# A change to a kernel

A Trainium2 kernel in Tile. Each change is traced through the code before it is run; then its result is given, and at the end why.

## The inputs

From the reference program:

~~~python
D_MODEL = 2048
BATCH = 1
SEQ = 256
DEPTH = 2
HEAD_DIM = 128
ROPE_THETA = 500000.0
ROPE_DIM = HEAD_DIM // 4
N_MEM = 256
X_HEADS = 4
MOBA_HEADS = 8
MOBA_BLOCK = 256
MOBA_TOPK = 3
MOBA_QCHUNK = 32
NSA_HEADS = 8
NSA_GROUPS = 2
NSA_CMP_LEN = 32
NSA_CMP_STRIDE = 16
NSA_SEL_LEN = 64
NSA_TOPK = 16
NSA_WINDOW = 512
NSA_QCHUNK = 64
WIN_QBLOCK = 128
RET_HEADS = 8
RET_DK = 256
RET_DV = 512
RET_CHUNK = 128
RET_THETA = 10000.0
D_FF = 5632
CONV_WIDTH = 3
N_EVEN = (DEPTH + 1) // 2
N_ODD = DEPTH // 2
RMS_EPS = 1e-6
NEG = -1e30
FORCE = 1e9
AB_SIZES = (MOBA_HEADS * HEAD_DIM,) * 3 + (NSA_HEADS * HEAD_DIM,) + (NSA_GROUPS * HEAD_DIM,) * 6 + (NSA_HEADS * 3,)
AB_COLS = sum(AB_SIZES)
C_SIZES = (RET_HEADS * RET_DK,) * 2 + (RET_HEADS * RET_DV,) * 2
C_COLS = sum(C_SIZES)
kernel_name = 'hybrid_moba_nsa_retention_convffn'
~~~

The reference program's inputs, by name, type and shape:

~~~text
x: float32 [1, 256, 2048]
mem: float32 [1, 256, 2048]
positions: int32 [1, 256]
norm_mix: float32 [2, 2048]
norm_cross: float32 [2, 2048]
norm_ffn: float32 [2, 2048]
norm_mem: float32 [2048]
norm_final: float32 [2048]
w_in_ab: float32 [1, 2048, 5656]
cmp_pe_k: float32 [1, 32, 128]
cmp_w1_k: float32 [1, 4096, 128]
cmp_w2_k: float32 [1, 128, 128]
cmp_pe_v: float32 [1, 32, 128]
cmp_w1_v: float32 [1, 4096, 128]
cmp_w2_v: float32 [1, 128, 128]
w_out_ab: float32 [1, 2048, 2048]
w_in_c: float32 [1, 2048, 12288]
ret_gn: float32 [1, 8, 512]
w_out_c: float32 [1, 4096, 2048]
w_q_x: float32 [2, 2048, 512]
w_kv_x: float32 [2, 2048, 1024]
w_o_x: float32 [2, 512, 2048]
w_up: float32 [2, 2048, 11264]
conv_w: float32 [2, 3, 11264]
conv_b: float32 [2, 11264]
w_down: float32 [2, 5632, 2048]
~~~

## The kernel

This version passes the check below.

~~~python
from contextlib import ExitStack
from collections import deque
from itertools import chain
import numpy as np
import concourse.bass as bass
import concourse.tile as tile
from concourse import mybir
from concourse._compat import with_exitstack
from concourse.masks import make_identity
F32 = mybir.dt.float32
F32R = mybir.dt.float32r
BF16 = mybir.dt.bfloat16
I32 = mybir.dt.int32
AF = mybir.ActivationFunctionType
ALU = mybir.AluOpType
AX = mybir.AxisListType
P = 128
S = 256
D = 2048
ND = D // P
EPS = 1e-6
NEG = -1e30
D_FF = 5632
NFF = D_FF // P
RET_HEADS = 8
FFN_CHUNKS = (6, 6, 8, 8, 8, 8)
MAGIC = 12582912.0
PI_IN = 3.1415925
def pieces(value, n, bits, top):
    out, rest, q = [], float(value), float(top)
    for _ in range(n):
        p = np.floor(rest / q) * q
        out.append(float(p))
        rest -= p
        q /= 2.0**bits
    out.append(float(np.float32(rest)))
    return out
@with_exitstack
def hybrid_kernel(ctx: ExitStack, tc: tile.TileContext, a, out):
    nc = tc.nc
    pe, act, dve, pool = nc.tensor, nc.scalar, nc.vector, nc.gpsimd
    sb = ctx.enter_context(tc.tile_pool(name="sb", bufs=1))
    ps = ctx.enter_context(tc.tile_pool(name="ps", bufs=1, space=bass.MemoryType.PSUM))
    count = [0]
    def new(shape, dt=F32, tag=None, bufs=1):
        count[0] += 1
        name = f"t{count[0]}"
        return sb.tile(shape, dt, name=name, tag=tag or name, bufs=bufs)
    def work(shape=(P, S), tag="w", bufs=12):
        return new(list(shape), F32, tag, bufs)
    def long():
        return new([P, 512], F32, "long", 9)
    def small(n):
        return new([P, n], F32, "small", 12)
    def acc_tile():
        count[0] += 1
        return ps.tile([P, 2, 512], F32, name=f"acc{count[0]}", tag="acc", bufs=2)
    def bank():
        count[0] += 1
        return ps.tile([P, 512], F32, name=f"bank{count[0]}", tag="bank", bufs=4)
    def slab_tile():
        return new([P, 2 * S], F32R, "xs", 32)
    ident = new([P, P])
    make_identity(nc, ident)
    ones = new([P, P])
    pool.memset(ones, 1.0)
    eps = new([P, 1])
    pool.memset(eps, EPS)
    ident_bf = new([P, P], BF16)
    def raw_tile():
        return new([P, 1024], F32, "raw", 4)
    class Tokens:
        def __init__(self, name, squares):
            self.src, self.parts, self.sq = a[name][0], {}, None
            if squares:
                self.sq = small(8)
        def load(self, i):
            for t in range(2):
                p = self.parts[t, i] = long()
                nc.sync.dma_start(p, self.src[t * P : (t + 1) * P, i * 512 : (i + 1) * 512])
        def slab(self, s):
            b = bank()
            for t in range(2):
                pe.transpose(b[:, t * P : (t + 1) * P], self.parts[t, s // 4][:, s % 4 * P : (s % 4 + 1) * P], ident)
            return b[:, 0:S]
        def squares(self, i):
            for t in range(2):
                junk = new([P, 512], F32, "p", 7)
                c = 4 * t + i
                act.activation(junk, self.parts[t, i], AF.Square, accum_out=self.sq[:, c : c + 1])
        def rms(self):
            v = small(2)
            dve.tensor_reduce(v, self.sq.rearrange("p (t i) -> p t i", t=2), axis=AX.X, op=ALU.add)
            return rsqrt_of(v, D)
    gains = {}
    def load_gains(key, srcs, eng=pool):
        n = sum(r for _, r in srcs)
        rows = work((P, P))
        r0 = 0
        for ap, r in srcs:
            eng.dma_start(rows[r0 : r0 + r, :], ap)
            r0 += r
        b = bank()
        pe.transpose(b[:, 0:n], rows[0:n, :], ident[0:n, 0:n])
        gains[key] = new([P, n])
        dve.tensor_copy(gains[key], b[:, 0:n])
    def per_slab(ap):
        return ap.rearrange("(s p) -> s p", p=P)
    class Norm:
        def __init__(self):
            self.acc = None
        def add(self, h):
            if self.acc is None:
                self.acc = new([P, S], F32, "nacc", 2)
                act.activation(self.acc, h, AF.Square)
            else:
                sq = work()
                act.activation(sq, h, AF.Square)
                dve.tensor_add(self.acc, self.acc, sq)
        def row(self):
            self.c = rsqrt_col(self.acc, D)
            self.r = new([P, S], F32, "rstd", 2)
            act.activation(self.r, on_rows(self.c), AF.Copy)
            return self.r
    def rsqrt_col(sums, n):
        b = bank()
        for t in range(2):
            pe.matmul(b[:, t : t + 1], sums[:, t * P : (t + 1) * P], ones[:, 0:1], start=True, stop=True)
        return rsqrt_of(b[:, 0:2], n)
    def rsqrt_of(sums, n):
        v = small(2)
        dve.tensor_scalar(v, sums, 1.0 / n, EPS, op0=ALU.mult, op1=ALU.add)
        i = new([P, 2], I32, "smalli", 4)
        dve.tensor_scalar(i, v.bitcast(I32), 1, None, op0=ALU.logical_shift_right)
        r = new([P, 2], I32, "rcol", 4)
        dve.tensor_scalar(r, i, -1.0, 1597463007.0, op0=ALU.mult, op1=ALU.add)
        r = r.bitcast(F32)
        dve.tensor_scalar_mul(v, v, -0.5)
        for _ in range(3):
            q = small(2)
            dve.tensor_mul(q, r, r)
            dve.tensor_mul(q, q, v)
            dve.scalar_tensor_tensor(r, q, 1.5, r, op0=ALU.add, op1=ALU.mult)
        return r
    def on_rows(col):
        b = bank()
        for t in range(2):
            pe.matmul(b[:, t * P : (t + 1) * P], col[:, t : t + 1].to_broadcast([P, P]), ident, start=True, stop=True)
        return b[:, 0:S]
    def xhat_hi(x, h, gcol):
        act.activation(x[:, 0:S], h, AF.Copy, scale=gcol)
    def xhat_lo(x, h, gcol):
        dve.scalar_tensor_tensor(x[:, S:], h, gcol, x[:, 0:S].bitcast(F32), op0=ALU.mult, op1=ALU.subtract)
    def xhat(h, gcol):
        x = slab_tile()
        xhat_hi(x, h, gcol)
        xhat_lo(x, h, gcol)
        return x
    def split(src):
        x = slab_tile()
        act.activation(x[:, 0:S], src, AF.Copy)
        dve.tensor_sub(x[:, S:], src, x[:, 0:S].bitcast(F32))
        return x
    def weights(w, s0, ns, c0, ncol):
        per = 1024 // ncol
        for r0 in range(0, ns, per):
            m = min(per, ns - r0)
            raw, hi, lo = raw_tile(), new([P, 1024], F32R, "whi", 4), new([P, 1024], F32R, "wlo", 4)
            row = (s0 + r0) * P
            nc.sync.dma_start(raw[:, 0 : m * ncol].rearrange("p (s c) -> p s c", c=ncol),
                              w[row : row + m * P, c0 : c0 + ncol].rearrange("(s p) c -> p s c", p=P))
            act.activation(hi[:, 0 : m * ncol], raw[:, 0 : m * ncol], AF.Copy)
            dve.tensor_sub(lo[:, 0 : m * ncol], raw[:, 0 : m * ncol], hi[:, 0 : m * ncol].bitcast(F32))
            for i in range(m):
                yield hi[:, i * ncol : (i + 1) * ncol], lo[:, i * ncol : (i + 1) * ncol]
    def product_b(w, xs, c0, evac, s0=0, n=2):
        run(product_b_steps(weights(w, s0, len(xs), c0, 2 * P), xs, evac), n=n)
    side = deque()
    def pump(n=2):
        for g in [side[i] for i in range(min(n, len(side)))]:
            if next(g, run) is run:
                side.remove(g)
    def run(*gens, n=2):
        gens = list(gens)
        while gens:
            for g in list(gens):
                if next(g, run) is run:
                    gens.remove(g)
                pump(n)
    def product_b_steps(ws, xs, evac, step=4, n=None):
        acc = acc_tile()
        n = n or len(xs)
        for k in range(n):
            hi, lo = next(ws)
            x = xs[k]
            for j in range(2):
                def hh(stop):
                    pe.matmul(acc[:, j, :], hi[:, j * P : (j + 1) * P], x, start=(k == 0), stop=stop)
                def lh():
                    pe.matmul(acc[:, j, 0:S], lo[:, j * P : (j + 1) * P], x[:, 0:S], start=False, stop=False)
                if k == n - 1:
                    lh()
                    hh(True)
                else:
                    hh(False)
                    lh()
            if k % step == step - 1 and k < n - 1:
                yield
        for j in range(2):
            evac(j, acc[:, j, :])
    def product_n(w, xs, c0, evac):
        b = bank()
        n = len(xs)
        ws = list(weights(w, 0, n, c0, 2 * P))
        for j in range(2):
            o, c = b[:, j * S : (j + 1) * S], slice(j * P, (j + 1) * P)
            for k, (hi, lo) in enumerate(ws):
                xh, xl = xs[k][:, 0:S], xs[k][:, S:]
                pe.matmul(o, hi[:, c], xh, start=(k == 0), stop=False)
                pe.matmul(o, hi[:, c], xl, start=False, stop=False)
                pe.matmul(o, lo[:, c], xh, start=False, stop=(k == n - 1))
        for j in range(2):
            evac(j, b[:, j * S : (j + 1) * S])
    def product_a(w, xs, c0, ncol, evac, n=2):
        run(product_a_steps(w, xs, c0, ncol, evac), n=n)
    def product_a_steps(w, xs, c0, ncol, evac):
        ws = weights(w, 0, len(xs), c0, ncol)
        acc = acc_tile()
        n = len(xs)
        for k in range(n):
            hi, lo = next(ws)
            for t in range(2):
                o = acc[:, t, 0:ncol]
                xh = xs[k][:, t * P : (t + 1) * P]
                xl = xs[k][:, S + t * P : S + (t + 1) * P]
                pe.matmul(o, xh, hi, start=(k == 0), stop=False)
                pe.matmul(o, xh, lo, start=False, stop=False)
                pe.matmul(o, xl, hi, start=False, stop=(k == n - 1))
            if (k + 1) % max(1, 1024 // ncol) == 0 and k < n - 1:
                yield
        for t in range(2):
            evac(t, acc[:, t, 0:ncol])
    def halves(acc):
        t = work()
        act.activation(t, acc[:, S:], AF.Copy)
        u = work()
        dve.tensor_add(u, acc[:, 0:S], t)
        return u
    def into(dst, acc, row):
        dve.tensor_mul(dst, halves(acc), row)
    hT = [new([P, S]) for _ in range(ND)]
    def feed(norm, xs, g):
        def f(s):
            xs.append(xhat(hT[s], g[:, s : s + 1]))
            norm.add(hT[s])
        return f
    x_in = Tokens("x", True)
    xs_mix = []
    held = [[], []]
    parts = [weights(a["w_in_ab"][0], 0, ND, 4096 + 256 * i, 256) for i in range(2)]
    ready = [deque(), deque()]
    first = [product_b_steps(iter(ready[i].popleft, None), xs_mix, lambda j, acc, i=i: held[i].append(halves(acc)), n=ND)
             for i in range(2)]
    engines = {mybir.EngineType.Activation, mybir.EngineType.DVE, mybir.EngineType.PE}
    with tc.manual_schedule(engines=engines):
        load_gains("mix", [(a["norm_mix"].rearrange("l (s p) -> (l s) p", p=P), 32)], nc.sync)
        for i in range(5):
            if i < 4:
                x_in.load(i)
                quad = range(4 * i, 4 * i + 4)
                for s in quad:
                    dve.tensor_copy(hT[s], x_in.slab(s))
                for s in quad:
                    xs_mix.append(slab_tile())
                    xhat_hi(xs_mix[s], hT[s], gains["mix"][:, s : s + 1])
                for s in quad:
                    xhat_lo(xs_mix[s], hT[s], gains["mix"][:, s : s + 1])
            if i > 0:
                for g in first:
                    next(g, None)
            if i < 4:
                for w, r in zip(parts, ready):
                    r.extend(next(w) for _ in range(4))
                x_in.squares(i)
        col = x_in.rms()
        row = new([P, S], F32, "rstd", 2)
        act.activation(row, on_rows(col), AF.Copy)
        kcv = [long().rearrange("p (g n) -> p g n", g=2) for _ in range(2)]
        for i in range(2):
            for j in range(2):
                dve.tensor_mul(kcv[i][:, j, :], held[i][j], row)
        load_gains("cross", [(a["norm_cross"].rearrange("l (s p) -> (l s) p", p=P), 32), (per_slab(a["norm_mem"]), 16)])
        load_gains("ffn", [(a["norm_ffn"].rearrange("l (s p) -> (l s) p", p=P), 32), (per_slab(a["norm_final"]), 16)])
        load_gains("misc", [(a["ret_gn"][0].rearrange("h (s p) -> (h s) p", p=P), 32), (a["cmp_pe_k"][0], 32),
                            (a["cmp_pe_v"][0], 32)])
        misc = gains["misc"]
        tri_f = work((P, P))
        pool.dma_start(tri_f, a["c_tri"])
        tri = new([P, P], BF16)
        dve.tensor_copy(tri, tri_f)
        dve.tensor_copy(ident_bf, ident)
        cmask = new([P, 2, 16])
        pool.dma_start(cmask, a["c_cmask"])
        conv = []
        for l in range(2):
            cp = new([P, 4, 88])
            for i in range(4):
                r = work((P, P))
                src = a["conv_w"][l, i] if i < 3 else a["conv_b"][l]
                pool.dma_start(r[0:88, :], src.rearrange("(j p) -> j p", p=P))
                b = bank()
                pe.transpose(b[:, 0:88], r[0:88, :], ident[0:88, 0:88])
                dve.tensor_copy(cp[:, i, :], b[:, 0:88])
            conv.append(cp)
    posi = new([P, S], I32, "w", 12)
    pool.dma_start(posi, a["positions"][0].partition_broadcast(P))
    posf = work()
    dve.tensor_copy(posf, posi)
    cst = new([P, 4])
    pool.dma_start(cst, a["c_cols"])
    ang = new([P, 512], F32, "p", 7)
    dve.tensor_scalar_mul(ang[:, 0:S], posf, cst[:, 0:1])
    dve.tensor_scalar_mul(ang[:, S:], posf, cst[:, 1:2])
    def reduce(x, period, parts):
        k = new([P, 512], F32, "p", 7)
        dve.tensor_scalar(k, x, 1.0 / period, MAGIC, op0=ALU.mult, op1=ALU.add)
        dve.tensor_scalar(k, k, MAGIC, None, op0=ALU.subtract)
        for c in parts:
            dve.scalar_tensor_tensor(x, k, -c, x, op0=ALU.mult, op1=ALU.add)
    two_pi = 2.0 * np.pi
    reduce(ang, two_pi * 4096, pieces(two_pi * 4096, 6, 7, 256.0))
    reduce(ang, two_pi, pieces(two_pi, 4, 7, 2.0**-4))
    ang_c = new([P, 512], F32, "p", 7)
    dve.tensor_scalar(ang_c, ang, np.pi / 2, -two_pi, op0=ALU.is_gt, op1=ALU.mult)
    dve.scalar_tensor_tensor(ang_c, ang, np.pi / 2, ang_c, op0=ALU.add, op1=ALU.add)
    sin_l, cos_l = [], []
    for src, dst in ((ang, sin_l), (ang_c, cos_l)):
        dve.tensor_scalar(src, src, PI_IN, -PI_IN, op0=ALU.min, op1=ALU.max)
        for half in (1, 0):
            t = new([P, S]) if half == 0 else new([P, S], F32, "k", 12)
            act.activation(t, src[:, half * S : half * S + S], AF.Sin)
            dst.append(t)
    def softmax(s, spans, scale=1.0, gate=None):
        p = new([P, 512], F32, "p", 7)
        nm, sm, r = small(2), small(2), small(2)
        for t, (c0, c1) in enumerate(spans):
            dve.tensor_reduce(nm[:, t : t + 1], s[:, c0:c1], axis=AX.X, op=ALU.max, negate=True)
        if scale != 1.0:
            dve.tensor_scalar_mul(nm, nm, scale)
        for t, (c0, c1) in enumerate(spans):
            act.activation(p[:, c0:c1], s[:, c0:c1], AF.Exp, bias=nm[:, t : t + 1], scale=scale,
                           accum_out=sm[:, t : t + 1])
        dve.reciprocal(r, sm)
        if gate is not None:
            dve.tensor_mul(r, r, gate)
        for t, (c0, c1) in enumerate(spans):
            dve.tensor_scalar_mul(p[:, c0:c1], p[:, c0:c1], r[:, t : t + 1])
        return p
    def transposed(p, blocks, width):
        b = bank()
        for i, (t, kb) in enumerate(blocks):
            c = t * width + kb * P
            pe.transpose(b[:, i * P : (i + 1) * P], p[:, c : c + P], ident)
        n = len(blocks) * P
        pt = new([P, 512], F32, "p", 7)
        act.activation(pt[:, 0:n], b[:, 0:n], AF.Copy)
        return pt
    CAUSAL = ((0, P), (P, 3 * P))
    def causal(q, k, gate=None):
        s = bank()
        pe.matmul(s[:, 0:P], q[:, 0:P], k[:, 0:P], start=True, stop=False)
        pe.matmul(s[:, 0:P], ident_bf, tri, start=False, stop=True)
        pe.matmul(s[:, P : 3 * P], q[:, P:], k, start=True, stop=False)
        pe.matmul(s[:, 2 * P : 3 * P], ident_bf, tri, start=False, stop=True)
        return softmax(s, CAUSAL, 1.0, gate)
    def causal_t(p):
        return transposed(p, [(0, 0), (0, 1), (0, 2)], 0)
    def pv(o, v, pt, c0, first=True, last=True):
        pe.matmul(o[:, 0:S], v[0][:, c0 : c0 + P], pt[:, 0:S], start=first, stop=False)
        pe.matmul(o[:, P:S], v[1][:, c0 : c0 + P], pt[:, S : 3 * P], start=False, stop=last)
    mem_rms = []
    def cross(l, xs, norm, head_done):
        row = norm.row()
        region = ExitStack()
        region.enter_context(tc.manual_schedule(engines={mybir.EngineType.PE}))
        scale = P**-0.5
        qt, kt = [], []
        def ev_q(j, acc):
            q = new([P, S], F32, "k", 12)
            into(q, acc, row)
            qt.append(q)
        mem = Tokens("mem", not mem_rms)
        xm = []
        def mem_steps():
            for i in range(4):
                mem.load(i)
            for i in range(4):
                for s in range(4 * i, 4 * i + 4):
                    xm.append(xhat(mem.slab(s), gains["cross"][:, 32 + s : 33 + s]))
                if not mem_rms:
                    mem.squares(i)
                yield
        side.append(mem_steps())
        product_b(a["w_q_x"][l], xs, 0, ev_q)
        product_b(a["w_q_x"][l], xs, 2 * P, ev_q)
        if not mem_rms:
            c, r = new([P, 2]), new([P, S])
            dve.tensor_copy(c, mem.rms())
            act.activation(r, on_rows(c), AF.Copy)
            mem_rms.extend((r, c))
        r_mem, c_mem = mem_rms
        def ev_k(j, acc):
            k = new([P, S], F32, "k", 12)
            into(k, acc, r_mem)
            kt.append(k)
        os, vs = [None] * 4, {}
        def head(h):
            yield
            s = bank()
            for t in range(2):
                pe.matmul(s[:, t * S : (t + 1) * S], qt[h][:, t * P : (t + 1) * P], kt[h], start=True, stop=True)
            p = softmax(s, ((0, S), (S, 2 * S)), scale)
            yield
            pt = transposed(p, [(t, kb) for kb in range(2) for t in range(2)], S)
            while h // 2 not in vs:
                yield
            v, c = vs[h // 2], h % 2 * P
            o = bank()
            for kb in range(2):
                pe.matmul(o[:, 0:S], v[:, kb, c : c + P], pt[:, kb * S : (kb + 1) * S], start=(kb == 0), stop=(kb == 1))
            os[h] = split(o[:, 0:S])
        for blk in range(2):
            product_b(a["w_kv_x"][l], xm, blk * 2 * P, ev_k, n=4)
            side.extend(head(2 * blk + i) for i in range(2))
        for blk in range(2):
            v = long().rearrange("p (t c) -> p t c", t=2)
            product_a(a["w_kv_x"][l], xm, 512 + blk * 2 * P, 2 * P,
                      lambda t, acc: act.activation(v[:, t, :], acc, AF.Copy, scale=c_mem[:, t : t + 1]), n=4)
            vs[blk] = v
        while side:
            pump(4)
        region.close()
        for blk in range(ND // 2):
            product_n(a["w_o_x"][l], os, blk * 2 * P, residual(2 * blk, head_done))
    def residual(s0, done=None):
        def ev(j, acc):
            h = hT[s0 + j]
            dve.tensor_add(h, h, acc[:, 0:S])
            if acc.shape[-1] > S:
                dve.tensor_add(h, h, acc[:, S:])
            if done is not None:
                done(s0 + j)
        return ev
    def out_product(w, xs, s0, done=None):
        for blk in range(ND // 2):
            product_b(w, xs, blk * 2 * P, residual(2 * blk, done), s0=s0)
    def mixer_ab(xs, row, col, kcv):
        w = a["w_in_ab"][0]
        scale = P**-0.5
        cos_k, cos_q, row_q = new([P, S], F32, "tabs", 3), new([P, S], F32, "tabs", 3), new([P, S], F32, "tabs", 3)
        sin_k = new([32, S])
        dve.tensor_copy(cos_k, row)
        dve.tensor_mul(cos_k[0:32, :], row[0:32, :], cos_l[0][0:32, :])
        dve.tensor_scalar_mul(cos_q, cos_k, scale)
        dve.tensor_scalar_mul(row_q, row, scale)
        dve.scalar_tensor_tensor(sin_k, sin_l[0][0:32, :], cst[0:32, 2:3], row[0:32, :], op0=ALU.mult, op1=ALU.mult)
        swap = [(i + 16) % 32 for i in range(32)]
        def rotated(dst, u, isq):
            m = work()
            dve.stream_shuffle(m[0:32, :], u[0:32, :], swap)
            dve.tensor_mul(dst, u, cos_q if isq else cos_k)
            dve.scalar_tensor_tensor(m[0:32, :], m[0:32, :], scale if isq else 1.0, sin_k, op0=ALU.mult, op1=ALU.mult)
            dve.tensor_add(dst[0:32, :], dst[0:32, :], m[0:32, :])
        def block(c0, ev):
            product_b(w, xs, c0, ev)
        def compress(i, kind, t, done):
            es = []
            v = t.rearrange("p g (n l) -> p l g n", l=16)
            for f in range(2):
                pe_t = misc[:, 32 + 32 * i + 16 * f : 48 + 32 * i + 16 * f]
                e = long()[:, 0:480].rearrange("p (l g n) -> p l g n", l=16, g=2)
                for g in range(2):
                    dve.tensor_add(e[:, :, g, :], v[:, :, g, f : f + 15], pe_t.unsqueeze(2).to_broadcast([P, 16, 15]))
                es.append(e)
            hp = bank()
            w1 = a["cmp_w1_" + kind][0].rearrange("(l d) j -> d l j", d=P)
            w2 = new([P, P], F32, "cmp_w2", 1)
            nc.sync.dma_start(w2, a["cmp_w2_" + kind][0])
            for f in range(4):
                r = raw_tile().rearrange("p (l j) -> p l j", j=P)
                nc.sync.dma_start(r, w1[:, 8 * f : 8 * f + 8, :])
                yield
                for li in range(8):
                    ll = 8 * f + li
                    pe.matmul(hp[:, 0:30], r[:, li, :], es[f // 2][:, ll % 16].rearrange("p g n -> p (g n)"),
                              start=(ll == 0), stop=(ll == 31))
            ex = small(32)
            act.activation(ex[:, 0:30], hp[:, 0:30], AF.Exp, scale=-1.0)
            dve.tensor_scalar_add(ex[:, 0:30], ex[:, 0:30], 1.0)
            dve.reciprocal(ex[:, 0:30], ex[:, 0:30])
            yield
            if kind == "k":
                hs = small(32)
                dve.tensor_mul(hs[:, 0:30], hp[:, 0:30], ex[:, 0:30])
                b = bank()
                pe.matmul(b[:, 0:30], w2, hs[:, 0:30], start=True, stop=True)
                kc = new([P, 2, 15])
                dve.tensor_copy(kc.rearrange("p g n -> p (g n)"), b[:, 0:30])
                done.append(kc)
            else:
                vcs = []
                for g in range(2):
                    hs = new([P, 4, 32], F32, "cmp_hs", 1)
                    pool.memset(hs, 0.0)
                    for r in range(4):
                        dve.tensor_mul(hs[:, r, 0:15], hp[:, 15 * g : 15 * g + 15], ex[:, 15 * g : 15 * g + 15])
                    b = bank()
                    pe.matmul(b[:, 0:P], hs.rearrange("p r n -> p (r n)"), w2, start=True, stop=True)
                    vc = new([P, P])
                    dve.tensor_copy(vc, b[:, 0:P])
                    vcs.append(vc)
                done.append(vcs)
        vs = long().rearrange("p (t c) -> p t c", t=2)
        vw = long().rearrange("p (t c) -> p t c", t=2)
        ks = [long().rearrange("p (g n) -> p g n", g=2) for _ in range(2)]
        gate = new([P, 2, 24])
        def ev_w(t, acc):
            act.activation(vw[:, t, :], acc[:, 0:256], AF.Copy, scale=col[:, t : t + 1])
            dve.tensor_scalar(gate[:, t, :], acc[:, 256:280], col[:, t : t + 1], -1.0, op0=ALU.mult, op1=ALU.mult)
        comp = []
        side.append(compress(0, "k", kcv[0], comp))
        product_a(w, xs, 4864, 256, lambda t, acc: act.activation(vs[:, t, :], acc, AF.Copy, scale=col[:, t : t + 1]))
        product_a(w, xs, 5376, 280, ev_w)
        act.activation(gate, gate, AF.Exp)
        dve.tensor_scalar_add(gate, gate, 1.0)
        dve.reciprocal(gate, gate)
        side.append(compress(1, "v", kcv[1], comp))
        block(4608, lambda j, acc: rotated(ks[0][:, j, :], halves(acc), False))
        block(5120, lambda j, acc: rotated(ks[1][:, j, :], halves(acc), False))
        while side:
            pump()
        kc, vc = comp
        gate_v = gate.rearrange("p t (h c) -> p t h c", c=3)
        def nsa_queries(g, blk, qr, qu):
            def ev(j, acc):
                u = halves(acc)
                q0 = new([P, S], F32, "k", 12)
                dve.tensor_mul(q0, u, row_q)
                q1 = new([P, S], F32, "k", 12)
                rotated(q1, u, True)
                qu.append(q0)
                qr.append(q1)
            block(3072 + (2 * g + blk) * 2 * P, ev)
        def nsa_group(g, qr, qu):
            yield
            sc = bank()
            scv = sc[:, 0:128].rearrange("p (t r n) -> p t r n", t=2, r=4)
            for t in range(2):
                for r in range(4):
                    pe.matmul(scv[:, t, r, 0:15], qu[r][:, t * P : (t + 1) * P], kc[:, g, :], start=True, stop=True)
            e = work((P, 2, 4, 16))
            pcp = work((P, 2, 4, 32))
            pool.memset(pcp, 0.0)
            for t in range(2):
                dve.tensor_add(e[:, t, :, 0:15], scv[:, t, :, 0:15],
                               cmask[:, t, 0:15].unsqueeze(1).to_broadcast([P, 4, 15]))
            mx = small(8)
            mxv = mx.rearrange("p (t r) -> p t r", t=2)
            dve.tensor_reduce(mxv, e[:, :, :, 0:15], axis=AX.X, op=ALU.max)
            dve.tensor_scalar_max(mx, mx, -1e29)
            for t in range(2):
                dve.tensor_sub(e[:, t, :, 0:15], e[:, t, :, 0:15],
                               mxv[:, t, :].unsqueeze(2).to_broadcast([P, 4, 15]))
            act.activation(e[:, :, :, 0:15], e[:, :, :, 0:15], AF.Exp)
            sm = small(8)
            smv = sm.rearrange("p (t r) -> p t r", t=2)
            dve.tensor_reduce(smv, e[:, :, :, 0:15], axis=AX.X, op=ALU.add)
            dve.tensor_scalar_max(sm, sm, 1e-30)
            dve.reciprocal(sm, sm)
            dve.tensor_mul(smv, smv, gate_v[:, :, 4 * g : 4 * g + 4, 0])
            for t in range(2):
                dve.tensor_mul(pcp[:, t, :, 0:15], e[:, t, :, 0:15],
                               smv[:, t, :].unsqueeze(2).to_broadcast([P, 4, 15]))
            side.extend(nsa_head(g, r, qr[r]) for r in range(4))
            yield
            b = bank()
            for t in range(2):
                pe.transpose(b[:, t * P : (t + 1) * P], pcp[:, t].rearrange("p r n -> p (r n)"), ident)
            pct = work()
            dve.tensor_copy(pct, b[:, 0:S])
            pcts[g] = pct
        def nsa_head(g, r, q):
            h = 4 * g + r
            p_s = causal(q, ks[0][:, g, :], gate_v[:, :, h, 1])
            p_w = causal(q, ks[1][:, g, :], gate_v[:, :, h, 2])
            yield
            t_s, t_w = causal_t(p_s), causal_t(p_w)
            yield
            o = bank()
            pe.matmul(o[:, 0:S], vc[g][32 * r : 32 * r + 32, :], pcts[g][32 * r : 32 * r + 32, :], start=True, stop=False)
            pv(o, (vs[:, 0], vs[:, 1]), t_s, g * P, first=False, last=False)
            pv(o, (vw[:, 0], vw[:, 1]), t_w, g * P, first=False)
            os[8 + h] = split(o[:, 0:S])
        def moba_head(i, q, k, v):
            yield
            p = causal(q, k)
            yield
            t = causal_t(p)
            yield
            o = bank()
            pv(o, v, t, (i % 4) * P)
            os[i] = split(o[:, 0:S])
        os, pcts = [None] * 16, {}
        for g in range(2):
            qr, qu = [], []
            for blk in range(2):
                nsa_queries(g, blk, qr, qu)
            side.append(nsa_group(g, qr, qu))
        for quad in range(2):
            v = [long(), long()]
            product_a(w, xs, 2048 + quad * 512, 512,
                      lambda t, acc: act.activation(v[t], acc, AF.Copy, scale=col[:, t : t + 1]))
            for pair in range(2):
                i0 = 4 * quad + 2 * pair
                qs, kk = [], []
                def evq(j, acc):
                    q = new([P, S], F32, "k", 12)
                    rotated(q, halves(acc), True)
                    qs.append(q)
                def evk(j, acc):
                    k = new([P, S], F32, "k", 12)
                    rotated(k, halves(acc), False)
                    kk.append(k)
                block(i0 * P, evq)
                block(1024 + i0 * P, evk)
                side.extend(moba_head(i0 + j, qs[j], kk[j], v) for j in range(2))
        order = list(range(8, 16)) + list(range(0, 8))
        return order, os
    def ffn(l, xs, norm, done):
        row = norm.row()
        cp = conv[l]
        w_up, w_down = a["w_up"][l], a["w_down"][l]
        def convolved(acc, j):
            t = work()
            act.activation(t, acc[:, S:], AF.Copy)
            u = long()[:, 0 : S + 2]
            pool.memset(u[:, 0:2], 0.0)
            dve.tensor_add(t, acc[:, 0:S], t)
            dve.tensor_mul(u[:, 2:], t, row)
            c = work()
            act.activation(c, u[:, 2:], AF.Identity, bias=cp[:, 3, j : j + 1], scale=cp[:, 2, j : j + 1])
            dve.scalar_tensor_tensor(c, u[:, 1 : S + 1], cp[:, 1, j : j + 1], c, op0=ALU.mult, op1=ALU.add)
            dve.scalar_tensor_tensor(c, u[:, 0:S], cp[:, 0, j : j + 1], c, op0=ALU.mult, op1=ALU.add)
            return c
        def up(s0, n):
            os = []
            for pair in range(n // 2):
                j0 = s0 + 2 * pair
                gs = []
                def ev_gate(j, acc):
                    c = convolved(acc, j0 + j)
                    sg = new([P, S], F32, "k", 12)
                    act.activation(sg, c, AF.Silu)
                    gs.append(sg)
                def ev_val(j, acc):
                    c = convolved(acc, NFF + j0 + j)
                    dve.tensor_mul(c, c, gs[j])
                    os.append(split(c))
                product_b(w_up, xs, j0 * P, ev_gate)
                product_b(w_up, xs, (NFF + j0) * P, ev_val)
            return os
        s0, prev = 0, None
        for n in FFN_CHUNKS:
            os = up(s0, n)
            if prev is not None:
                out_product(w_down, prev[1], prev[0])
            prev = (s0, os)
            s0 += n
        out_product(w_down, prev[1], prev[0], done)
    def mixer_c(xs, norm, done):
        row, col = norm.row(), norm.c
        w = a["w_in_c"][0]
        cos_r, sin_r = new([P, S], F32, "tabs", 3), new([P, S], F32, "tabs", 3)
        dve.tensor_mul(cos_r, cos_l[1], row)
        dve.tensor_mul(sin_r, sin_l[1], row)
        def rot_block(c0):
            us = []
            product_b(w, xs, c0, lambda j, acc: us.append(halves(acc)))
            r = long().rearrange("p (d n) -> p d n", d=2)
            m = work()
            dve.tensor_mul(r[:, 0, :], us[0], cos_r)
            dve.tensor_mul(m, us[1], sin_r)
            dve.tensor_sub(r[:, 0, :], r[:, 0, :], m)
            m = work()
            dve.tensor_mul(r[:, 1, :], us[0], sin_r)
            dve.tensor_mul(m, us[1], cos_r)
            dve.tensor_add(r[:, 1, :], r[:, 1, :], m)
            return r
        def head(h):
            dec = new([P, S], F32, "k", 12)
            pool.dma_start(dec, a["c_decay"][h])
            q = rot_block(h * 2 * P)
            k = rot_block(D + h * 2 * P)
            v = [long(), long()]
            def ev_v(t, acc):
                sm = small(1)
                act.activation(v[t], acc, AF.Identity, scale=col[:, t : t + 1], accum_out=sm)
                dve.tensor_scalar_mul(sm, sm, -1.0 / 512)
                dve.tensor_scalar_add(v[t], v[t], sm)
            product_a(w, xs, 2 * D + h * 512, 512, ev_v)
            sgs = []
            y = [long(), long()]
            def ev_g(j, acc):
                u = work()
                into(u, acc, row)
                g = new([P, S], F32, "k", 12)
                act.activation(g, u, AF.Silu)
                sgs.append(g)
            def attend():
                sp = bank()
                for d in range(2):
                    pe.matmul(sp[:, 0:S], k[:, d, 0:P], q[:, d, :], start=(d == 0), stop=(d == 1))
                for d in range(2):
                    pe.matmul(sp[:, S : S + P], k[:, d, P:], q[:, d, P:], start=(d == 0), stop=(d == 1))
                pr = new([P, 512], F32, "p", 7)
                dve.tensor_mul(pr[:, 0:S], sp[:, 0:S], dec)
                dve.tensor_mul(pr[:, S : S + P], sp[:, S : S + P], dec[:, 0:P])
                yield
                ssq = None
                for half in range(2):
                    b = bank()
                    for i in range(2):
                        c0 = (2 * half + i) * P
                        o = b[:, i * S : (i + 1) * S]
                        pe.matmul(o, v[0][:, c0 : c0 + P], pr[:, 0:S], start=True, stop=False)
                        pe.matmul(o[:, P:], v[1][:, c0 : c0 + P], pr[:, S : S + P], start=False, stop=True)
                    act.activation(y[half], b, AF.Copy)
                    sq = new([P, 512], F32, "p", 7)
                    act.activation(sq, b, AF.Square)
                    part = work()
                    dve.tensor_add(part, sq[:, 0:S], sq[:, S:])
                    if half:
                        dve.tensor_add(ssq, ssq, part)
                    else:
                        ssq = part
                yield
                yield
                c = rsqrt_col(ssq, 512)
                yield
                yield
                rs = work()
                act.activation(rs, on_rows(c), AF.Copy)
                for s in range(4):
                    ys = y[s // 2][:, s % 2 * S : (s % 2 + 1) * S]
                    dve.scalar_tensor_tensor(ys, ys, misc[:, 4 * h + s : 4 * h + s + 1], rs, op0=ALU.mult, op1=ALU.mult)
            side.append(attend())
            for blk in range(2):
                product_b(w, xs, 2 * D + 4096 + h * 512 + blk * 2 * P, ev_g)
            assert not side
            os = []
            for s in range(4):
                z = work()
                dve.tensor_mul(z, y[s // 2][:, s % 2 * S : (s % 2 + 1) * S], sgs[s])
                os.append(split(z))
            return os
        prev = None
        for hp in range(RET_HEADS // 2):
            with tc.manual_schedule(engines={mybir.EngineType.PE}):
                os = head(2 * hp) + head(2 * hp + 1)
            if prev is not None:
                out_product(a["w_out_c"][0], prev[1], prev[0])
            prev = (8 * hp, os)
        out_product(a["w_out_c"][0], prev[1], prev[0], done)
    n_cross = Norm()
    xs_c = []
    fc = feed(n_cross, xs_c, gains["cross"])
    class Ordered:
        def __init__(self, order, os):
            self.order, self.os = order, os
        def __getitem__(self, k):
            return self.os[self.order[k]]
    def mix_out(blk, os):
        w = a["w_out_ab"][0]
        ws = chain(weights(w, 8, 8, blk * 2 * P, 2 * P), weights(w, 0, 8, blk * 2 * P, 2 * P))
        return product_b_steps(ws, os, residual(2 * blk, fc), n=ND)
    with tc.manual_schedule(engines={mybir.EngineType.PE}):
        os = Ordered(*mixer_ab(xs_mix, row, col, kcv))
        print("side", len(side)); run(mix_out(0, os), mix_out(1, os))
    assert not side
    for blk in range(2, ND // 2):
        run(mix_out(blk, os))
    n_ffn = Norm()
    xs_f = []
    cross(0, xs_c, n_cross, feed(n_ffn, xs_f, gains["ffn"]))
    n_mix = Norm()
    xs_m = []
    ffn(0, xs_f, n_ffn, feed(n_mix, xs_m, gains["mix"][:, ND:]))
    n_cross = Norm()
    xs_c = []
    mixer_c(xs_m, n_mix, feed(n_cross, xs_c, gains["cross"][:, ND : 2 * ND]))
    n_ffn = Norm()
    xs_f = []
    cross(1, xs_c, n_cross, feed(n_ffn, xs_f, gains["ffn"][:, ND : 2 * ND]))
    n_fin = Norm()
    fin = {}
    def final(s):
        n_fin.add(hT[s])
        y = work()
        act.activation(y, hT[s], AF.Copy, scale=gains["ffn"][:, 32 + s : 33 + s])
        b = bank()
        for t in range(2):
            if s % 4 == 0:
                fin[t, s // 4] = new([P, 512], F32, "xs", 32)
            pe.transpose(b[:, t * P : (t + 1) * P], y[:, t * P : (t + 1) * P], ident)
            act.activation(fin[t, s // 4][:, s % 4 * P : (s % 4 + 1) * P], b[:, t * P : (t + 1) * P], AF.Copy)
    ffn(1, xs_f, n_ffn, final)
    c_fin = rsqrt_col(n_fin.acc, D)
    for q in range(4):
        for t in range(2):
            o = fin[t, q]
            if t == 0:
                dve.tensor_scalar_mul(o, o, c_fin[:, t : t + 1])
            else:
                act.activation(o, o, AF.Copy, scale=c_fin[:, t : t + 1])
            (nc.sync if t == 0 else act).dma_start(out[0, t * P : (t + 1) * P, q * 512 : (q + 1) * 512], o)
def constants():
    q, k = np.arange(P)[:, None], np.arange(P)[None, :]
    tri = np.where(k <= q, 0.0, NEG).astype(np.float32)
    tok = np.arange(2)[None, :, None] * P + np.arange(P)[:, None, None]
    cmask = np.where(np.arange(16)[None, None, :] * 16 + 31 <= tok, 0.0, NEG).astype(np.float32)
    def inv(theta, half):
        e = -np.arange(half, dtype=np.float32) / np.float32(half)
        return np.power(np.float64(np.float32(theta)), e.astype(np.float64)).astype(np.float32)
    cols = np.zeros((P, 4), np.float32)
    cols[:, 0] = inv(10000.0, 128)
    cols[:, 1] = inv(500000.0, 16)[np.arange(P) % 16]
    cols[:, 2] = np.where(np.arange(P) % 32 < 16, -1.0, 1.0)
    g = 1.0 - 2.0 ** (-5.0 - np.arange(RET_HEADS))
    n, m = np.arange(2 * P)[None, None, :], np.arange(P)[None, :, None]
    decay = np.where(n >= m, g[:, None, None] ** np.maximum(n - m, 0), 0.0) / 16.0
    return {"c_tri": tri, "c_cmask": cmask, "c_cols": cols, "c_decay": decay.astype(np.float32)}
_INS = ['x', 'mem', 'positions', 'norm_mix', 'norm_cross', 'norm_ffn', 'norm_mem', 'norm_final', 'w_in_ab',
        'cmp_pe_k', 'cmp_w1_k', 'cmp_w2_k', 'cmp_pe_v', 'cmp_w1_v', 'cmp_w2_v', 'w_out_ab', 'w_in_c', 'ret_gn',
        'w_out_c', 'w_q_x', 'w_kv_x', 'w_o_x', 'w_up', 'conv_w', 'conv_b', 'w_down']
def kernel(**inputs):
    import concourse.bacc as _bacc
    from concourse.bass_utils import run_bass_kernel_spmd as _run
    nc = _bacc.Bacc("TRN2", target_bir_lowering=False, num_devices=1)
    arrays, args = {}, {}
    data = {n: np.ascontiguousarray(inputs[n]) for n in _INS}
    data.update(constants())
    for name, v in data.items():
        arrays[f"in_{name}_dram"] = v
        args[name] = nc.dram_tensor(f"in_{name}_dram", v.shape, mybir.dt.from_np(v.dtype), kind="ExternalInput").ap()
    out = nc.dram_tensor("out_0_dram", (1, S, D), F32, kind="ExternalOutput").ap()
    with tile.TileContext(nc) as tc:
        hybrid_kernel(tc, args, out)
    r = _run(nc, [arrays], core_ids=[0])
    return r.results[0]["out_0_dram"]
~~~

## The check

Each version is built for the chip and then run in the instruction-level simulator with its race detector on. The run must end, and the outputs must be finite and agree with the reference within bounds. A version can fail by a data race, a semaphore race, a deadlock, NaN or inf, wrong values, a read of memory that it has not written, or a refusal by the build. The simulator fills memory that was never written with NaN and refuses most reads of bytes that still belong to an earlier tile. Tile gives a tile its slot at its first write; tiles of one tag take their slots in the order in which the code first writes them, while other ready work may be reordered; a deadlock over slots is found when the kernel is built.

## Change 1, to the kernel above

~~~diff
--- before.py
+++ after.py
@@ -117,10 +117,17 @@
                 sq = work()
                 act.activation(sq, h, AF.Square)
                 dve.tensor_add(self.acc, self.acc, sq)
+        def row_steps(self):
+            self.r = new([P, S], F32, "rstd", 2)
+            yield
+            yield
+            self.c = rsqrt_col(self.acc, D)
+            yield
+            yield
+            act.activation(self.r, on_rows(self.c), AF.Copy)
         def row(self):
-            self.c = rsqrt_col(self.acc, D)
-            self.r = new([P, S], F32, "rstd", 2)
-            act.activation(self.r, on_rows(self.c), AF.Copy)
+            for _ in self.row_steps():
+                pass
             return self.r
     def rsqrt_col(sums, n):
         b = bank()
@@ -283,35 +290,37 @@
                     r.extend(next(w) for _ in range(4))
                 x_in.squares(i)
         col = x_in.rms()
-        row = new([P, S], F32, "rstd", 2)
+    row = new([P, S], F32, "rstd", 2)
+    kcv = [long().rearrange("p (g n) -> p g n", g=2) for _ in range(2)]
+    conv = [new([P, 4, 88]) for _ in range(2)]
+    tri = new([P, P], BF16)
+    cmask = new([P, 2, 16])
+    def setup_steps():
         act.activation(row, on_rows(col), AF.Copy)
-        kcv = [long().rearrange("p (g n) -> p g n", g=2) for _ in range(2)]
         for i in range(2):
             for j in range(2):
                 dve.tensor_mul(kcv[i][:, j, :], held[i][j], row)
-        load_gains("cross", [(a["norm_cross"].rearrange("l (s p) -> (l s) p", p=P), 32), (per_slab(a["norm_mem"]), 16)])
-        load_gains("ffn", [(a["norm_ffn"].rearrange("l (s p) -> (l s) p", p=P), 32), (per_slab(a["norm_final"]), 16)])
+        yield
         load_gains("misc", [(a["ret_gn"][0].rearrange("h (s p) -> (h s) p", p=P), 32), (a["cmp_pe_k"][0], 32),
                             (a["cmp_pe_v"][0], 32)])
-        misc = gains["misc"]
+        yield
         tri_f = work((P, P))
         pool.dma_start(tri_f, a["c_tri"])
-        tri = new([P, P], BF16)
         dve.tensor_copy(tri, tri_f)
         dve.tensor_copy(ident_bf, ident)
-        cmask = new([P, 2, 16])
         pool.dma_start(cmask, a["c_cmask"])
-        conv = []
+        load_gains("cross", [(a["norm_cross"].rearrange("l (s p) -> (l s) p", p=P), 32), (per_slab(a["norm_mem"]), 16)])
+        yield
+        load_gains("ffn", [(a["norm_ffn"].rearrange("l (s p) -> (l s) p", p=P), 32), (per_slab(a["norm_final"]), 16)])
         for l in range(2):
-            cp = new([P, 4, 88])
             for i in range(4):
+                yield
                 r = work((P, P))
                 src = a["conv_w"][l, i] if i < 3 else a["conv_b"][l]
                 pool.dma_start(r[0:88, :], src.rearrange("(j p) -> j p", p=P))
                 b = bank()
                 pe.transpose(b[:, 0:88], r[0:88, :], ident[0:88, 0:88])
-                dve.tensor_copy(cp[:, i, :], b[:, 0:88])
-            conv.append(cp)
+                dve.tensor_copy(conv[l][:, i, :], b[:, 0:88])
     posi = new([P, S], I32, "w", 12)
     pool.dma_start(posi, a["positions"][0].partition_broadcast(P))
     posf = work()
@@ -380,14 +389,13 @@
         pe.matmul(o[:, P:S], v[1][:, c0 : c0 + P], pt[:, S : 3 * P], start=False, stop=last)
     mem_rms = []
     def cross(l, xs, norm, head_done):
-        row = norm.row()
         region = ExitStack()
         region.enter_context(tc.manual_schedule(engines={mybir.EngineType.PE}))
         scale = P**-0.5
         qt, kt = [], []
         def ev_q(j, acc):
             q = new([P, S], F32, "k", 12)
-            into(q, acc, row)
+            into(q, acc, norm.r)
             qt.append(q)
         mem = Tokens("mem", not mem_rms)
         xm = []
@@ -400,9 +408,8 @@
                 if not mem_rms:
                     mem.squares(i)
                 yield
-        side.append(mem_steps())
-        product_b(a["w_q_x"][l], xs, 0, ev_q)
-        product_b(a["w_q_x"][l], xs, 2 * P, ev_q)
+        side.extend((norm.row_steps(), mem_steps()))
+        run(*[product_b_steps(weights(a["w_q_x"][l], 0, ND, 2 * P * blk, 2 * P), xs, ev_q) for blk in range(2)])
         if not mem_rms:
             c, r = new([P, 2]), new([P, S])
             dve.tensor_copy(c, mem.rms())
@@ -420,6 +427,7 @@
             for t in range(2):
                 pe.matmul(s[:, t * S : (t + 1) * S], qt[h][:, t * P : (t + 1) * P], kt[h], start=True, stop=True)
             p = softmax(s, ((0, S), (S, 2 * S)), scale)
+            yield
             yield
             pt = transposed(p, [(t, kb) for kb in range(2) for t in range(2)], S)
             while h // 2 not in vs:
@@ -474,6 +482,9 @@
         def block(c0, ev):
             product_b(w, xs, c0, ev)
         def compress(i, kind, t, done):
+            while "misc" not in gains:
+                yield
+            misc = gains["misc"]
             es = []
             v = t.rearrange("p g (n l) -> p l g n", l=16)
             for f in range(2):
@@ -498,6 +509,7 @@
             act.activation(ex[:, 0:30], hp[:, 0:30], AF.Exp, scale=-1.0)
             dve.tensor_scalar_add(ex[:, 0:30], ex[:, 0:30], 1.0)
             dve.reciprocal(ex[:, 0:30], ex[:, 0:30])
+            yield
             yield
             if kind == "k":
                 hs = small(32)
@@ -528,6 +540,7 @@
             act.activation(vw[:, t, :], acc[:, 0:256], AF.Copy, scale=col[:, t : t + 1])
             dve.tensor_scalar(gate[:, t, :], acc[:, 256:280], col[:, t : t + 1], -1.0, op0=ALU.mult, op1=ALU.mult)
         comp = []
+        side.append(setup_steps())
         side.append(compress(0, "k", kcv[0], comp))
         product_a(w, xs, 4864, 256, lambda t, acc: act.activation(vs[:, t, :], acc, AF.Copy, scale=col[:, t : t + 1]))
         product_a(w, xs, 5376, 280, ev_w)
@@ -583,6 +596,8 @@
                                smv[:, t, :].unsqueeze(2).to_broadcast([P, 4, 15]))
             side.extend(nsa_head(g, r, qr[r]) for r in range(4))
             yield
+            yield
+            yield
             b = bank()
             for t in range(2):
                 pe.transpose(b[:, t * P : (t + 1) * P], pcp[:, t].rearrange("p r n -> p (r n)"), ident)
@@ -593,6 +608,7 @@
             h = 4 * g + r
             p_s = causal(q, ks[0][:, g, :], gate_v[:, :, h, 1])
             p_w = causal(q, ks[1][:, g, :], gate_v[:, :, h, 2])
+            yield
             yield
             t_s, t_w = causal_t(p_s), causal_t(p_w)
             yield
@@ -752,7 +768,7 @@
                 act.activation(rs, on_rows(c), AF.Copy)
                 for s in range(4):
                     ys = y[s // 2][:, s % 2 * S : (s % 2 + 1) * S]
-                    dve.scalar_tensor_tensor(ys, ys, misc[:, 4 * h + s : 4 * h + s + 1], rs, op0=ALU.mult, op1=ALU.mult)
+                    dve.scalar_tensor_tensor(ys, ys, gains["misc"][:, 4 * h + s : 4 * h + s + 1], rs, op0=ALU.mult, op1=ALU.mult)
             side.append(attend())
             for blk in range(2):
                 product_b(w, xs, 2 * D + 4096 + h * 512 + blk * 2 * P, ev_g)
@@ -773,7 +789,6 @@
         out_product(a["w_out_c"][0], prev[1], prev[0], done)
     n_cross = Norm()
     xs_c = []
-    fc = feed(n_cross, xs_c, gains["cross"])
     class Ordered:
         def __init__(self, order, os):
             self.order, self.os = order, os
@@ -785,7 +800,8 @@
         return product_b_steps(ws, os, residual(2 * blk, fc), n=ND)
     with tc.manual_schedule(engines={mybir.EngineType.PE}):
         os = Ordered(*mixer_ab(xs_mix, row, col, kcv))
-        print("side", len(side)); run(mix_out(0, os), mix_out(1, os))
+        fc = feed(n_cross, xs_c, gains["cross"])
+        run(mix_out(0, os), mix_out(1, os))
     assert not side
     for blk in range(2, ND // 2):
         run(mix_out(blk, os))
~~~

### Trace

1. The hunks in order.
 - `Norm.row_steps`: splits `row` into a generator; tag "rstd" (2 slots), one bank from `rsqrt_col`, one from `on_rows`.
 - Setup: `row`, `kcv`, `conv`, `tri` and `cmask` become handles made outside. Everything that fills them moves into the generator `setup_steps`. `misc` stops being a local of the kernel.
 - `cross`: `row` becomes `norm.r`; `row_steps` and `mem_steps` go onto `side`; the two query products are interleaved.
 - `cross` `head`: one extra yield.
 - `compress`: spins until `"misc" in gains`; one extra yield later.
 - `mixer_ab`: `side.append(setup_steps())` before the first `compress`.
 - `nsa_group`: two extra yields; `nsa_head`: one.
 - `attend`: reads `gains["misc"]`.
 - `fc` moves after `mixer_ab`; the print goes.

2. `row_steps`: is `norm.r` set before `ev_q` reads it? The first `next` sets `self.r`, the third makes `self.c`, the fifth issues the activation. In `run`, each product step is followed by `pump(2)`, and `product_b_steps` with n=16 yields at k=3, 7 and 11. Rounds 1 and 2 give four pumps. In round 3, the pump after the first product is the fifth. The first `ev_q` runs in round 4, after six pumps. The activation is traced ahead of its reader, so this holds.

3. `mem_steps` over the same pumps: are the four squares traced before `mem.rms()`? Nexts 1 to 4 build slabs 0-15 and call `squares(0..3)`, with pump 4 the last. `mem.rms()` comes after the whole `run`. PSUM: two `acc` tiles of two banks plus four `bank` tiles make eight banks. That closes.

4. The setup values. For each: who writes it, under that name, before the first read in code order?
 - `gains["cross"]`: `fc` is now formed after `mixer_ab` returns, and `mixer_ab` contains `while side: pump()` after the last `block(5120, ...)`. `setup_steps` is exhausted there. Closed.
 - `cmask`, `tri`, `ident_bf`: first read in `nsa_group` and `causal`, after the same drain. Closed.
 - `conv`: read in `ffn`, much later. Closed.
 - `kcv`: `compress` sits behind `setup_steps` in `side`, and setup's first `next` writes all four halves. The `while "misc" not in gains` loop also keeps `compress` from reading until setup's second `next`. Closed.
 - `misc` in `compress` is bound from `gains["misc"]`; `attend` uses the dictionary directly. No stale name remains among the printed uses.

5. `row` itself. The handle is `row = new([P, S], F32, "rstd", 2)`. Its only write is now the first line of `setup_steps`: `act.activation(row, on_rows(col), AF.Copy)`. A generator body does nothing until its first `next`, which only `pump` gives, and `pump` is called only from `run` or the explicit drains. The question is whether any read of `row` is traced before that first pump.

 The call is `mixer_ab(xs_mix, row, col, kcv)`. Its opening lines, which no hunk touches, are:
 - `dve.tensor_copy(cos_k, row)`
 - `dve.tensor_mul(cos_k[0:32, :], row[0:32, :], cos_l[0][0:32, :])`
 - `dve.tensor_scalar_mul(row_q, row, scale)`
 - `dve.scalar_tensor_tensor(sin_k, ..., row[0:32, :], ...)`

 These run straight away on entry. Further down come `comp = []` and only then `side.append(setup_steps())`. The first pump occurs inside `product_a(w, xs, 4864, 256, ...)`, after that product's first yield.

6. Can anything earlier write `row`? Before `mixer_ab`, the manual-schedule block ends at `col = x_in.rms()`. The position and sine code between does not name `row`, and no `run` or `pump` stands there: the `first` generators are driven by `next(g, None)` directly. `side` is empty on entry. In the old code the activation preceded the call; it is now behind it. Four VectorE reads of `row` are therefore traced with no earlier writer.

7. Could reordering rescue it? Dependencies are recorded in the order the code issues instructions. The four reads come first, so the later ScalarE write is at most a write after a read, held back behind them; no edge makes the reads wait for the write. The only tile in "rstd" so far is this one, so there is no previous content of that tag either. Whatever bytes the reads reach were never written for this tile: NaN fill, or another tile's bytes. If the reads were let through, those bytes would spread into `cos_k`, `cos_q`, `row_q` and `sin_k`, and from there into every rotated query and key. Since a slot comes with the first write, the builder may also stop over a read of a tile with no slot. The printed lines do not show which message comes first, but the underlying act is a read of unwritten memory.

8. Extra yields, `nsa_group`: is `pcts[g]` set before `nsa_head` reads it? The group now takes five nexts, with heads appended at the second and `pcts[g]` set in the fifth. Head 0 starts alongside the group's third `next` and reads `pcts` at its own fourth. Group 3, 4, 5 line up with head 1, 2, 3, and the read comes one pump later. For g=1, the group sits ahead of its heads with the same spacing. Closed.

9. Does `side` still drain for `mix_out`? Group 1 is appended with seven units of group 0's heads left. The first `product_a` of quad 0 and the following pair give 16 pumps; by hand the last NSA head finishes at pump 15. `moba_head` is unchanged at four nexts. The last two are appended before `mix_out` and finish in its first four pumps, while `os[6]` and `os[7]` are needed only at k=14 and 15, in round 4. `assert not side` holds.

10. `cross` `head` and `attend`: `cross` drains with `while side: pump(4)`, so one more yield only delays. `attend` has the same yields as before.

11. Weighing. The one certain fault is step 5: `cos_k`'s copy and its three neighbours read `row` ahead of its only write, on every schedule. No other fault was found. NaN reaching a value, or a refusal or deadlock over the missing slot, would be another face of the same read. The forecast is a failure as a read of memory that was never written.

Verdict before the run: it reads memory that it has not written, or goes out of bounds (chance of passing: 3 in 100).

### Result

The version read memory that it had not written, or went out of bounds.

~~~text
RuntimeError: Attempt to read data for sbuf tensor t114_456 (id: 100) accessed memory that's uninitialized
~~~

## Trying a fix

Step 5 found this fault. Counting the `new`, `bank` and `acc_tile` calls in trace order gives `t114` to `row`, directly after `x_in.rms()` used 107 to 113. Its only write must precede its reads in `mixer_ab`; the multiplications into `kcv` can stay in `setup_steps`.

~~~diff
--- before.py
+++ after.py
@@ -291,5 +291,6 @@
                 x_in.squares(i)
         col = x_in.rms()
-    row = new([P, S], F32, "rstd", 2)
+        row = new([P, S], F32, "rstd", 2)
+        act.activation(row, on_rows(col), AF.Copy)
     kcv = [long().rearrange("p (g n) -> p g n", g=2) for _ in range(2)]
     conv = [new([P, 4, 88]) for _ in range(2)]
@@ -297,5 +298,4 @@
     cmask = new([P, 2, 16])
     def setup_steps():
-        act.activation(row, on_rows(col), AF.Copy)
         for i in range(2):
             for j in range(2):
~~~

`row` is written in the first manual block, as in the passing kernel, before the reads that open `mixer_ab`. The four `held` tiles still wait in tag "w" until the first pump, but twelve slots leave room for `posi` and `posf`. The first `compress` ends at pump 8, before the second is appended, so their single `cmp_w2` slot should not block. A hidden slot deadlock in the new interleavings is the main remaining risk. Chance of passing: 85 in 100.

The patched version passed the check.

The pass confirms that writing `row` before `mixer_ab` cures the fault, on the simulator's check only, since the patched version was not run on a chip. It gives up one part of the change, the deferral of the row broadcast into `side`; all else in `setup_steps` stays there. By the same ordering the line could also stand just ahead of `dve.tensor_copy(cos_k, row)`, which was not run. No slot deadlock appeared.

## Why change 1 failed

A read is ordered only after writes already issued when it is traced; a write issued later can only be ordered behind it. In the original kernel the activation in the setup block, ahead of the call, protected these reads.

A chip would be expected to compute with whatever those SBUF bytes held, giving wrong rotary tables (inferred, not run).

The trace in hindsight. The forecast was right, by the real cause. Steps 5 and 6 decided it.

Step 8 is false in one place: for g=1 "the group sits ahead of its heads with the same spacing". One head of group 0 still holds a place in `pump(2)` during group 1's third `next`, so head 0 starts with the group's fourth. It reads `pcts` two pumps after the write, not one; the closure stands.

The other counts recount correctly: six pumps before the first `ev_q`, seven units left, the last NSA head at pump 15. The pass of the patched version agrees with those closures.

Step 7 left open which message comes; the result settles it as an uninitialized SBUF read, not a refused build or a deadlock.

To carry over. When a write of a tile moves into a generator driven by a later pump, list every read that needs it, in straight-line code and in other generators, and check that the `next` that reaches the write is issued before each of them.
